# Regrouping of the adaLN modulation chunks: chunk 17 moves from the first mixer to the second, with the matching changes to unit order, PE order, DVE sums and the conv output bias

A Trainium2 kernel in raw Bass, reviewed for correctness before it was run.

## The reference

~~~python
import jax, jax.numpy as jnp
from jax import lax
import numpy as np
D_MODEL = 1024
BATCH = 1
SEQ = 256
DEPTH = 2
N_MIXERS = 2
N_ATTN_LAYERS = (DEPTH + 1) // 2
N_CONV_LAYERS = DEPTH // 2
N_HEADS = 8
QK_NOPE_DIM = 128
QK_ROPE_DIM = 64
QK_HEAD_DIM = QK_NOPE_DIM + QK_ROPE_DIM
V_HEAD_DIM = 128
Q_LORA_RANK = 768
KV_LORA_RANK = 256
ROPE_THETA = 10000.0
Q_BLOCK = 128
CONV_WIDTH = 31
CONV_DIM = D_MODEL
N_EXPERTS = 16
N_GROUPS = 4
EXPERTS_PER_GROUP = N_EXPERTS // N_GROUPS
TOP_K = 2
EXPERT_FF = 512
NORM_EPS = 1e-6
kernel_name = 'hybrid_mla_conformer_grouped_moe'
def rms_norm(x, g):
    xf = x.astype(jnp.float32)
    y = xf * lax.rsqrt(jnp.mean(xf * xf, axis=-1, keepdims=True) + NORM_EPS)
    return y.astype(x.dtype) * g
def layer_norm(x, g, b):
    xf = x.astype(jnp.float32)
    mu = jnp.mean(xf, axis=-1, keepdims=True)
    var = jnp.mean(jnp.square(xf - mu), axis=-1, keepdims=True)
    y = (xf - mu) * lax.rsqrt(var + NORM_EPS)
    return y.astype(x.dtype) * g + b
def rope(x, positions):
    half = QK_ROPE_DIM // 2
    inv_freq = 1.0 / (ROPE_THETA ** (jnp.arange(half, dtype=jnp.float32) * (2.0 / QK_ROPE_DIM)))
    ang = positions.astype(jnp.float32)[..., None] * inv_freq
    cos = jnp.cos(ang)[:, :, None, :]
    sin = jnp.sin(ang)[:, :, None, :]
    x1 = x[..., :half].astype(jnp.float32)
    x2 = x[..., half:].astype(jnp.float32)
    out = jnp.concatenate([x1 * cos - x2 * sin, x2 * cos + x1 * sin], axis=-1)
    return out.astype(x.dtype)
def causal_block_attention(q, k, v):
    b, s, h, dqk = q.shape
    nb = s // Q_BLOCK
    scale = QK_HEAD_DIM ** -0.5
    q_blocks = q.reshape(b, nb, Q_BLOCK, h, dqk).transpose(1, 0, 2, 3, 4)
    k_pos = jnp.arange(s)
    def one_block(args):
        qb, blk = args
        q_pos = blk * Q_BLOCK + jnp.arange(Q_BLOCK)
        scores = jnp.einsum('bqhd,bkhd->bhqk', qb, k, preferred_element_type=jnp.float32) * scale
        mask = k_pos[None, :] <= q_pos[:, None]
        scores = jnp.where(mask[None, None], scores, -jnp.inf)
        p = jax.nn.softmax(scores, axis=-1)
        return jnp.einsum('bhqk,bkhd->bqhd', p.astype(v.dtype), v)
    out = lax.map(one_block, (q_blocks, jnp.arange(nb)))
    return out.transpose(1, 0, 2, 3, 4).reshape(b, s, h, v.shape[-1])
def mla_mixer(h, positions, w_dqkv, q_norm_g, w_uq, kv_norm_g, w_ukv, qk_q_g, qk_k_g, w_o):
    b, s, _ = h.shape
    lat = h @ w_dqkv
    c_q = rms_norm(lat[..., :Q_LORA_RANK], q_norm_g)
    c_kv = rms_norm(lat[..., Q_LORA_RANK:Q_LORA_RANK + KV_LORA_RANK], kv_norm_g)
    k_pe = lat[..., Q_LORA_RANK + KV_LORA_RANK:]
    q = (c_q @ w_uq).reshape(b, s, N_HEADS, QK_HEAD_DIM)
    kv = (c_kv @ w_ukv).reshape(b, s, N_HEADS, QK_NOPE_DIM + V_HEAD_DIM)
    k_nope, v = kv[..., :QK_NOPE_DIM], kv[..., QK_NOPE_DIM:]
    k = jnp.concatenate([k_nope, jnp.broadcast_to(k_pe[:, :, None, :], (b, s, N_HEADS, QK_ROPE_DIM))], axis=-1)
    q = rms_norm(q, qk_q_g)
    k = rms_norm(k, qk_k_g)
    q = jnp.concatenate([q[..., :QK_NOPE_DIM], rope(q[..., QK_NOPE_DIM:], positions)], axis=-1)
    k = jnp.concatenate([k[..., :QK_NOPE_DIM], rope(k[..., QK_NOPE_DIM:], positions)], axis=-1)
    o = causal_block_attention(q, k, v)
    return o.reshape(b, s, N_HEADS * V_HEAD_DIM) @ w_o
def conformer_conv_mixer(h, pw1_w, pw1_b, dw_w, dw_b, ln_g, ln_b, pw2_w, pw2_b):
    u = h @ pw1_w + pw1_b
    u = u[..., :CONV_DIM] * jax.nn.sigmoid(u[..., CONV_DIM:])
    u = lax.conv_general_dilated(
        u, dw_w[:, None, :], window_strides=(1,), padding=[(CONV_WIDTH - 1, 0)],
        dimension_numbers=('NWC', 'WIO', 'NWC'), feature_group_count=CONV_DIM) + dw_b
    u = jax.nn.silu(layer_norm(u, ln_g, ln_b))
    return u @ pw2_w + pw2_b
def route(h, router_w, router_bias):
    b, s, _ = h.shape
    logits = jnp.einsum('bsd,de->bse', h.astype(jnp.float32), router_w.astype(jnp.float32))
    scores = jax.nn.sigmoid(logits)
    biased = scores + router_bias.astype(jnp.float32)
    grouped = biased.reshape(b, s, N_GROUPS, EXPERTS_PER_GROUP)
    group_score = jnp.sum(lax.top_k(grouped, TOP_K)[0], axis=-1)
    g_sel = jnp.argmax(group_score, axis=-1)
    g_idx = jnp.broadcast_to(g_sel[..., None, None], (b, s, 1, EXPERTS_PER_GROUP))
    in_group = jnp.take_along_axis(grouped, g_idx, axis=2)[:, :, 0, :]
    _, local_idx = lax.top_k(in_group, TOP_K)
    expert_idx = g_sel[..., None] * EXPERTS_PER_GROUP + local_idx
    w = jnp.take_along_axis(scores, expert_idx, axis=-1)
    w = w / jnp.sum(w, axis=-1, keepdims=True)
    gates = jnp.sum(jax.nn.one_hot(expert_idx, N_EXPERTS, dtype=jnp.float32) * w[..., None], axis=-2)
    return gates
def moe_ffn(h, gates, w_gate, w_up, w_down):
    out = jnp.zeros_like(h)
    for e in range(N_EXPERTS):
        a = jax.nn.silu(h @ w_gate[e]) * (h @ w_up[e])
        out = out + gates[..., e:e + 1].astype(h.dtype) * (a @ w_down[e])
    return out
def setup_inputs(seed: int = 0) -> dict:
    key = jax.random.key(seed)
    ks = jax.random.split(key, 32)
    f32 = jnp.float32
    D = D_MODEL
    def nrm(k, shape, fan_in, mult=1.0):
        return jax.random.normal(k, shape, f32) * (mult * fan_in ** -0.5)
    def gain(k, shape):
        return 1.0 + 0.05 * jax.random.normal(k, shape, f32)
    def bias(k, shape):
        return 0.01 * jax.random.normal(k, shape, f32)
    x = jax.random.normal(ks[0], (BATCH, SEQ, D), f32)
    c = jax.random.normal(ks[1], (BATCH, D), f32)
    offsets = jax.random.randint(ks[2], (BATCH, 1), 0, 1024, dtype=jnp.int32)
    positions = (offsets + jnp.arange(SEQ, dtype=jnp.int32)[None, :]).astype(jnp.int32)
    NA, NC = N_ATTN_LAYERS, N_CONV_LAYERS
    return {
        'x': x,
        'c': c,
        'positions': positions,
        'ada_w': nrm(ks[3], (DEPTH, D, 6 * D), D, 0.5),
        'ada_b': bias(ks[4], (DEPTH, 6 * D)),
        'norm1_g': gain(ks[5], (DEPTH, D)),
        'norm2_g': gain(ks[6], (DEPTH, D)),
        'mla_w_dqkv': nrm(ks[7], (NA, D, Q_LORA_RANK + KV_LORA_RANK + QK_ROPE_DIM), D),
        'mla_q_norm_g': gain(ks[8], (NA, Q_LORA_RANK)),
        'mla_w_uq': nrm(ks[9], (NA, Q_LORA_RANK, N_HEADS * QK_HEAD_DIM), Q_LORA_RANK),
        'mla_kv_norm_g': gain(ks[10], (NA, KV_LORA_RANK)),
        'mla_w_ukv': nrm(ks[11], (NA, KV_LORA_RANK, N_HEADS * (QK_NOPE_DIM + V_HEAD_DIM)), KV_LORA_RANK),
        'mla_qk_q_g': gain(ks[12], (NA, QK_HEAD_DIM)),
        'mla_qk_k_g': gain(ks[13], (NA, QK_HEAD_DIM)),
        'mla_w_o': nrm(ks[14], (NA, N_HEADS * V_HEAD_DIM, D), N_HEADS * V_HEAD_DIM),
        'conv_pw1_w': nrm(ks[15], (NC, D, 2 * CONV_DIM), D),
        'conv_pw1_b': bias(ks[16], (NC, 2 * CONV_DIM)),
        'conv_dw_w': nrm(ks[17], (NC, CONV_WIDTH, CONV_DIM), CONV_WIDTH),
        'conv_dw_b': bias(ks[18], (NC, CONV_DIM)),
        'conv_ln_g': gain(ks[19], (NC, CONV_DIM)),
        'conv_ln_b': bias(ks[20], (NC, CONV_DIM)),
        'conv_pw2_w': nrm(ks[21], (NC, CONV_DIM, D), CONV_DIM),
        'conv_pw2_b': bias(ks[22], (NC, D)),
        'router_w': nrm(ks[23], (D, N_EXPERTS), D),
        'router_bias': bias(ks[24], (N_EXPERTS,)),
        'moe_w_gate': nrm(ks[25], (DEPTH, N_EXPERTS, D, EXPERT_FF), D),
        'moe_w_up': nrm(ks[26], (DEPTH, N_EXPERTS, D, EXPERT_FF), D),
        'moe_w_down': nrm(ks[27], (DEPTH, N_EXPERTS, EXPERT_FF, D), EXPERT_FF),
    }
def reference(x, c, positions, ada_w, ada_b, norm1_g, norm2_g,
              mla_w_dqkv, mla_q_norm_g, mla_w_uq, mla_kv_norm_g, mla_w_ukv,
              mla_qk_q_g, mla_qk_k_g, mla_w_o,
              conv_pw1_w, conv_pw1_b, conv_dw_w, conv_dw_b, conv_ln_g, conv_ln_b,
              conv_pw2_w, conv_pw2_b,
              router_w, router_bias, moe_w_gate, moe_w_up, moe_w_down):
    mod_all = jnp.einsum('bd,lde->lbe', jax.nn.silu(c), ada_w) + ada_b[:, None, :]
    for i in range(DEPTH):
        shift1, scale1, gate1, shift2, scale2, gate2 = jnp.split(mod_all[i][:, None, :], 6, axis=-1)
        h = rms_norm(x, norm1_g[i]) * (1 + scale1) + shift1
        j = i // N_MIXERS
        if i % N_MIXERS == 0:
            y = mla_mixer(h, positions, mla_w_dqkv[j], mla_q_norm_g[j], mla_w_uq[j],
                          mla_kv_norm_g[j], mla_w_ukv[j], mla_qk_q_g[j], mla_qk_k_g[j], mla_w_o[j])
        else:
            y = conformer_conv_mixer(h, conv_pw1_w[j], conv_pw1_b[j], conv_dw_w[j], conv_dw_b[j],
                                     conv_ln_g[j], conv_ln_b[j], conv_pw2_w[j], conv_pw2_b[j])
        x = x + gate1 * y
        h = rms_norm(x, norm2_g[i]) * (1 + scale2) + shift2
        gates = route(h, router_w, router_bias)
        x = x + gate2 * moe_ffn(h, gates, moe_w_gate[i], moe_w_up[i], moe_w_down[i])
    return x
_drawn_inputs = setup_inputs
def setup_inputs(seed=0):
    import zlib
    import numpy as np
    out = dict(_drawn_inputs(seed))
    spreads = {}
    factors = {'mla_q_norm_g': 3.514,
     'mla_kv_norm_g': 3.592,
     'mla_qk_q_g': 3.844,
     'mla_qk_k_g': 4.864,
     'conv_pw1_b': 8.0,
     'conv_dw_b': 4.19,
     'conv_ln_g': 3.281,
     'conv_ln_b': 34.403,
     'conv_pw2_b': 24.923}
    for name, (base, spread) in spreads.items():
        noise = np.random.default_rng([zlib.crc32(name.encode()), seed]).standard_normal(out[name].shape)
        drawn = base * np.exp(spread * noise) if base else spread * noise
        out[name] = __import__('jax').numpy.asarray(drawn.astype(out[name].dtype))
    for name, factor in factors.items():
        out[name] = (out[name] * factor).astype(out[name].dtype)
    return out
~~~

## The kernel before

This version passed the check below.

Parts that the change does not touch are left out, as marked.

~~~python
from contextlib import ExitStack
import concourse.bass as bass
from concourse import mybir
P = 128
D = 1024
T = 256
KD = D // P
NT = T // P
HEADS = 8
PAIRS = HEADS // 2
NOPE = 128
ROPE = 64
QK = NOPE + ROPE
VD = 128
QR = 768
KVR = 256
KQ = QR // P
KKV = KVR // P
TAPS = 31
PADL = TAPS - 1
E = 16
GRP = 4
PER = E // GRP
FF = 512
KF = FF // P
SLOTS = 2 * T
SB = SLOTS // P
EPS = 1e-6
SCALE = float(QK) ** -0.5
RING = 3
SLOT_F = KD * 576
PIECE = 2048
PBUF = 3
MAXB = E + 3
NTAB = 2 * MAXB + 2
NWORK = 13840
PE_TAPS = 13
VC = {}
_at = 0
for _name, _n in (("norm1", 2 * KD), ("norm2", 2 * KD), ("ada_b", 2 * 48), ("q_norm", KQ), ("kv_norm", KKV),
                  ("gq_nope", 1), ("gk_nope", 1), ("gq_rope", 1), ("gk_rope", 1), ("inv_freq", 1),
                  ("pw1_b", 2 * KD), ("dw_b", KD), ("ln_g", KD), ("ln_b", KD), ("pw2_b", KD), ("c", KD),
                  ("dw_w", KD * TAPS), ("router_w", KD * E)):
    VC[_name] = _at
    _at += _n
NVEC = _at
CC = {}
# ... lines 48 to 53 left out
    _at += _n
NCON = _at
ALU = mybir.AluOpType
ACT = mybir.ActivationFunctionType
AX = mybir.AxisListType.X
F32 = mybir.dt.float32
I32 = mybir.dt.int32
F32R = mybir.dt.float32r
TWO_PI = 6.283185307179586
PI_A = 6.28125
PI_B = 0.0019350051879882812
PI_C = TWO_PI - PI_A - PI_B
MAGIC = 12582912.0
POOL_ADA = [4, 6, 8, 10, 12, 14, 16, 18, 19, 20, 22]
DVE_ADA = [a for a in range(24) if a not in POOL_ADA]
ADA_GROUPS = ((0, 4), (4, 12), (12, 19), (19, 24))
ADA_ORDER = (0, 1, 2, 3, 5, 4, 7, 6, 9, 8, 11, 10, 13, 12, 15, 14, 17, 16, 18, 19, 20, 21, 22, 23)
ADA_MIXER1 = 19
def pieces_of(u):
    return 3 if u == ("dqkv", 1) else 2
def unit_plan():
    def ada(*a):
        return [("ada", i) for i in a]
    first = ada(0, 1, 2, 3) + [("dqkv", 0), ("dqkv", 1)] + ada(4, 5) + [("ukv", 0)] + ada(6, 7) + [("uq", 0)]
    first += ada(8) + [("uq", 1)] + ada(9) + [("uq", 2)] + ada(10, 11) + [("wo", 0)] + ada(12, 13)
    first += [("wo", 1)] + ada(14, 15, 16, 17, 18)
    second = [("pw1", 0), ("pw1", 1)] + ada(19) + [("pw1", 2)] + ada(20) + [("pw1", 3)] + ada(21, 22, 23)
    second += [("pw2", 0), ("pw2", 1)]
    return first, second
def build(nc, xT, vec, con, rbias, pos, ada_w, w_dqkv, w_uq, w_ukv, w_o, pw1, pw2, w_gate, w_up, w_down, out):
    ctx = ExitStack()
    with ctx:
        def sb(name, shape, dt=F32):
            return ctx.enter_context(nc.sbuf_tensor(name, shape, dt))
        def sem(name):
            return ctx.enter_context(nc.semaphore(name))
        PS = ctx.enter_context(nc.psum_tensor("ps", [P, 8, 512], F32))
        ring = [sb(f"ring{s}", [P, SLOT_F]) for s in range(RING)]
        piece_hi = [sb(f"piece_hi{s}", [P, PIECE], F32R) for s in range(PBUF)]
        piece_lo = [sb(f"piece_lo{s}", [P, PIECE], F32R) for s in range(PBUF)]
        RX = sb("acts_split", [P, 2 * KD * T], F32R)
        XT = sb("XT", [P, KD, T])
        hT = sb("hT", [P, KD, T])
        V = sb("vecs", [P, NVEC])
        C = sb("consts", [P, NCON])
        rb = sb("router_bias", [P, E])
        mods = sb("mods", [P, 2, 48])
        gsc = sb("norm_gain", [P, 4, KD])
        sc = sb("silu_c", [P, KD])
# ... lines 103 to 107 left out
        WORK = sb("work", [P, NWORK])
# ... lines 109 to 155 left out
        diag = view(7424, 2, PE_TAPS, P)
        gate_bias = view(7424 + 2 * PE_TAPS * P, KD)
        hflat = hT[:].rearrange("p k t -> p (k t)")
        def ada_acc(a):
            if a in POOL_ADA:
                return pool_acc[:, POOL_ADA.index(a) % 2, :]
            b = DVE_ADA.index(a) % 2
            return WORK[:, 9472 + 512 * b:9472 + 512 * b + 512] if a < 4 else hflat[:, 512 * b:512 * b + 512]
        def vcol(name, i=0, n=1):
            return V[:, VC[name] + i:VC[name] + i + n]
        def con_(name, n=P, at=0, rows=P):
            return C[0:rows, CC[name] + at:CC[name] + at + n]
        ident, ones = con_("ident"), con_("ones")
        LT = range(2)
# ... lines 170 to 176 left out
        ada_summed, ada_pooled = sems("ada_summed ada_pooled")
        silu_c, ada_done, ada_rows, ada_turned, ada_stored, mods_ready = sems(
            "silu_c ada_done ada_rows ada_turned ada_stored mods_ready")
        dve_seq, pool_seq, eps_ready = sems("dve_seq pool_seq eps_ready")
        resid = sem("residual_updated")
        norm_sq, norm_sum, norm_root, norm_scaled, h_ready, xh_ready, xl_ready = sems(
# ... lines 183 to 209 left out
        def unit_shape(kind, i):
            if kind == "dqkv":
                return (KD, (512, 576)[i])
            return {"ada": (KD, 512), "ukv": (2, 2048), "uq": (KQ, 512), "wo": (KD, 512), "pw1": (KD, 512),
                    "pw2": (KD, 512)}[kind]
        def unit_ap(kind, i):
            k, n = unit_shape(kind, i)
            return ring[at_of[(kind, i)] % RING][:, 0:k * n].rearrange("p (k n) -> p k n", n=n)
        def unit_source(kind, i):
            if kind == "ada":
                l, j = divmod(i, 12)
                return ada_w[l].rearrange("(k p) n -> p k n", p=P)[:, :, j * 512:(j + 1) * 512]
            w = {"dqkv": w_dqkv, "ukv": w_ukv, "uq": w_uq, "wo": w_o, "pw1": pw1, "pw2": pw2}[kind]
            w = w.rearrange("(k p) n -> p k n", p=P)
            n = unit_shape(kind, i)[1]
# ... lines 225 to 258 left out
        WHY = "computed from at most 512 picks of 16 experts"
# ... lines 260 to 272 left out
        HTOK_BANKS = (5, 6, 4, 3)
        CONV_BANKS = (5, 6, 4, 5)
        block = ctx.enter_context(nc.Block())
        @block.sync
        def _(sp):
# ... lines 278 to 284 left out
            def mixer_units(mx):
# ... lines 286 to 288 left out
                for n, (kind, i) in enumerate(units[mx]):
# ... lines 290 to 301 left out
                    if not mx and n == 0:
                        sp.dma_start(XT[:], xT).then_inc(x_in, 16)
                        sp.dma_start(C[:], con).then_inc(con_in, 16)
                        sp.dma_start(posi, pos).then_inc(pos_in, 16)
# ... lines 306 to 348 left out
            for k in range(0, KD, 2):
                sp.wait_ge(resid, 3 * KD + k + 2)
                sp.dma_start(out[:, k:k + 2, :], XT[:, k:k + 2, :]).then_inc(stored, 16)
            sp.wait_ge(stored, 16 * (KD // 2))
        def wait_unit(eng, mx, u):
# ... lines 354 to 358 left out
        def _(pe):
# ... lines 360 to 365 left out
            def ada(i):
                a = ADA_ORDER[i]
                if a in POOL_ADA:
                    pe.wait_ge(ada_pooled, POOL_ADA.index(a) + 1)
                else:
                    pe.wait_ge(ada_summed, DVE_ADA.index(a) + 1)
                group = [g for g, (first, _) in enumerate(ADA_GROUPS) if first == i]
                if group and group[0]:
# ... lines 374 to 379 left out
                else:
                    first, end = ADA_GROUPS[g]
                    ins = mm(PS[0:HEADS, 7, :], con_("hsel", HEADS, HEADS * (a - first)), ada_acc(a),
                             start=(i == first), stop=(i == end - 1))
                ins.then_inc(ada_done, 1)
            def ada_turn(g):
                pe.wait_ge(ada_rows, g)
# ... lines 387 to 519 left out
            def attn_values(h):
# ... lines 521 to 534 left out
                mm(b[:, P:T], vt[:, 1, h * VD:(h + 1) * VD], pt[:, T:T + P], start=False,
                   stop=True).then_inc(o_done, 1)
            def project(mx, first, free):
                for i in range(4):
                    if mx == 0 and i in (1, 2):
                        ada(11 + i)
                    if mx == 1 and i == 3:
                        ada_turn(3)
                    _, hi, lo, _, _ = mixer_piece(mx, first + i)
                    piece_in(2 * mx, first + i)
                    for m in range(2):
                        for k in range(KD):
# ... lines 547 to 580 left out
                        ada_turn(1)
                attn_values(HEADS - 1)
                project(0, 13, lambda k: pe.wait_ge(ol_ready, k + 1))
            def conv(c):
                pe.wait_ge(diag_ready, c + 1)
                pe.wait_ge(glu_ready, c + 1)
                if c == 6:
                    pe.wait_ge(conv_ready, 1)
                at = (c % 2) * T
                for j in range(PE_TAPS):
                    ins = mm(PS[:, CONV_BANKS[c // 2], at:at + T], diag[:, c % 2, j, :], upad[:, c, j:j + T], start=(j == 0),
                             stop=(j == PE_TAPS - 1))
                ins.then_inc(conv_pe, 1)
            def mixer1():
                norm_sums(2)
                for n in range(8):
                    i, half = divmod(n, 2)
                    _, hi, lo, _, _ = mixer_piece(1, n)
                    piece_in(2, n)
                    b = n % 4
                    if n >= 4:
                        pe.wait_ge(glu_ready, 2 * (i - 1))
                    for m in range(2):
                        for k in range(KD):
                            if n == 0 and m == 0:
                                pe.wait_ge(xl_ready, 4 + k // 2 + 1)
                            ins = mm3(PS[:, b, m * T:(m + 1) * T],
                                      (hi[:, k, m * P:(m + 1) * P], lo[:, k, m * P:(m + 1) * P]),
                                      (xh[:, k, :], xl[:, k, :]), k == 0, k == KD - 1)
                    ins.then_inc(glu_done, 1)
                    pe.wait_ge(glu_done, n + 1)
# ... lines 612 to 622 left out
                for k in range(KD):
                    pe.wait_ge(conv_ready, max(k // 2, 1) + 1)
                    ins = mm(PS[:, 6, 0:T], ones, cacc[:, k, :], start=(k == 0), stop=(k == KD - 1))
                ins.then_inc(ln_sum, 1)
                for k in range(KD):
                    pe.wait_ge(ln_sq, k // 2 + 1)
                    ins = mm(PS[:, 5, 0:T], ones, sq[:, k, :], start=(k == 0), stop=(k == KD - 1))
                ins.then_inc(ln_var, 1)
                for i in (21, 22, 23):
                    ada(i)
                project(1, 8, lambda k: pe.wait_ge(xl_ready, 8 + k // 2 + 1))
            def moe(l):
                ph, n = 2 * l + 1, 2 * l + 1
                norm_sums(n)
                if l == 0:
                    for i in (14, 15, 16):
                        ada(i)
                for t in range(NT):
                    for k in range(KD):
                        if t == 0:
                            pe.wait_ge(h_ready, 8 * n + k + 1)
                        ins = mm(PS[:, 0, t * E:(t + 1) * E], hT[:, k, t * P:(t + 1) * P],
                                 vcol("router_w", k * E, E), start=(k == 0), stop=(k == KD - 1))
                ins.then_inc(logits_done, 1)
                for i in range(4):
                    t, half = divmod(i, 2)
                    for j in range(4):
                        ins = tr(PS[:, HTOK_BANKS[i], j * P:(j + 1) * P],
                                 hT[:, half * 4 + j, t * P:(t + 1) * P], ident)
                    ins.then_inc(htok_done, 1)
                pe.wait_ge(picks_ready, l + 1)
                picks = [small[:, 256 + t * E:256 + (t + 1) * E] for t in range(NT)]
                b = PS[:, 1, :]
                mm(b[:, 0:E], con_("before"), picks[0], start=True, stop=True)
                mm(b[:, E:2 * E], con_("before"), picks[1], start=True, stop=False)
                mm(b[:, E:2 * E], ones, picks[0], start=False, stop=True)
                for t in range(NT):
                    ins = mm(b[0:E, 64:64 + P], picks[t], ones, start=(t == 0), stop=(t == NT - 1))
                ins.then_inc(counts_done, 1)
                if l == 0:
                    ada(17)
                pe.wait_ge(count_rows, l + 1)
                c16, n16 = small[0:E, 512:512 + P], small[0:E, 640:641]
                b = PS[:, 2, :]
                mm(b[:, 0:E], c16, con_("tri16", E, 0, E), start=True, stop=True)
                mm(b[0:E, 64:65], con_("tri16", E, 0, E), c16[:, 0:1], start=True, stop=True)
                mm(b[0:E, 65:66], con_("tri16", E, 0, E), n16, start=True, stop=True).then_inc(offs_done, 1)
                pe.wait_ge(htokl_ready, 4 * l + 4)
                banks = (5, 6, 4, 0)
                for k in range(KD):
                    if k == 0:
                        pe.wait_ge(perm_ready, 2 * l + NT)
                    if k >= 4:
                        pe.wait_ge(gather_stored, 8 * l + k - 3)
                    if k == 4:
                        pe.wait_ge(slots_ready, l + 1)
# ... lines 679 to 689 left out
                def y_turn(j):
                    pe.wait_ge(y_stored[l], nth(j, 2))
                    for half in range(2):
# ... lines 693 to 695 left out
                        ins.then_inc(ytt_done[l], 1)
                def gate_up(j, first, second=False):
                    pe.wait_ge(hcl_ready[l], nth(j))
                    if not first:
                        pe.wait_ge(silu_done[l], nth(j, 1, -1))
                    for i in range(8):
                        u, q = divmod(i, 4)
                        if i == 1 and not first:
                            act_turn(after(j, -1))
                        if i == 6 and not (first or second):
                            y_turn(after(j, -2))
                        _, hi, lo = moe_piece(j, i)
# ... lines 708 to 736 left out
                    if s % 2:
                        ins.then_inc(wpt_done, 1)
                gate_up((None, 2), False, True)
                down((None, 2), (None, 1))
                with pe.Fori(0, inner + 1) as r:
                    gate_up((r, 3), False)
                    down((r, 3), (r, 2))
                final = (inner, 3)
                act_turn(final)
                y_turn(after(final, -1))
                down(after(final), final, True)
                pe.wait_ge(yta_stored[l], nth(final, 1, -1))
                pe.wait_ge(ytd_stored[l], nth(final, 1, -1))
                y_turn(final)
                if l == 0:
                    ada(18)
                    ada_turn(2)
                pe.wait_ge(yta_stored[l], nth(final))
                pe.wait_ge(ytd_stored[l], nth(final))
                for i in range(8):
                    s, half = divmod(i, 2)
                    if i >= 2:
                        pe.wait_ge(ysl_stored, 8 * l + i - 1)
                    for j in range(4):
                        k = half * 4 + j
                        ins = tr(PS[:, 5 + i % 2, j * P:(j + 1) * P], yT[:, k, s * P:(s + 1) * P], ident)
                    ins.then_inc(ysl_done, 1)
                pe.wait_ge(ysl_stored, 8 * l + 8)
                for k in range(KD):
                    for s in range(SB):
                        ins = mm(PS[:, k // 2, (k % 2) * T:(k % 2 + 1) * T], ysl[:, s, k * P:(k + 1) * P],
# ... lines 768 to 775 left out
        def _(act_e):
            A = nc.scalar.activation
            act_e.wait_ge(eps_ready, 2)
            act_e.wait_ge(vec_in, 16)
            A(sc[:], vcol("c", 0, KD), ACT.Silu).then_inc(silu_c, 1)
            def norm(n):
                if n == 2:
                    for i in range(PBUF):
                        hi(1, i)
                for i in range(4):
                    if n == 0:
                        act_e.wait_ge(x_in, 16)
                    else:
                        act_e.wait_ge(resid, KD * (n - 1) + 2 * i + 2)
                    A(norm_squares(n)[:, 2 * i:2 * i + 2, :], XT[:, 2 * i:2 * i + 2, :], ACT.Square).then_inc(norm_sq, 1)
                act_e.wait_ge(norm_sum, n + 1)
                A(root[:, 0:T], PS[:, 4, 0:T], ACT.Sqrt, bias=eps[:, 0:1], scale=1.0 / D).then_inc(norm_root, 1)
# ... lines 793 to 800 left out
                for k in range(KD):
                    if k % 2 == 0 and n % 2 == 0 and k:
                        split_pair(hT, h_ready, KD * n, k // 2 - 1)
                    act_e.wait_ge(norm_scaled, 4 * n + k // 2 + 1)
                    A(hT[:, k, :], hT[:, k, :], ACT.Identity, bias=mods[:, l, 24 * w + k:24 * w + k + 1],
                      scale=gsc[:, n, k:k + 1]).then_inc(h_ready, 1)
                if n % 2 == 0:
# ... lines 808 to 833 left out
            def ada_row_copy(g):
                act_e.wait_ge(ada_done, ADA_GROUPS[g][1])
                A(root[0:HEADS, :], PS[0:HEADS, 7, :], ACT.Copy).then_inc(ada_rows, 1)
            def two(b):
# ... lines 838 to 846 left out
            def store_k(n, pair):
                act_e.wait_ge(item_done, n + 1)
                ks = slice(2 * pair, 2 * pair + 2)
                if n == 5:
                    act_e.wait_ge(lat_sum, 1)
                A(kn[:, ks, :], two(n % 4), ACT.Identity, scale=vcol("gk_nope"))
                A(sq[:, ks, :], two(n % 4), ACT.Square).then_inc(item_stored, 1)
            def store_v(n, t, half):
                act_e.wait_ge(item_done, n + 1)
                A(vt[:, t, half * 512:(half + 1) * 512], PS[:, n % 4, :], ACT.Copy).then_inc(item_stored, 1)
            def store_q(i):
# ... lines 858 to 862 left out
                dst, s, gain = ((qn[:, 2 * g:2 * g + 2, :], sq[:, 2 * g:2 * g + 2, :], "gq_nope") if i < 4 else
                                (qr[:, 2 * g:2 * g + 2, :], sq_rope[:, 2 * g:2 * g + 2, :], "gq_rope"))
                A(dst, two(n % 4), ACT.Identity, scale=vcol(gain))
                A(s, two(n % 4), ACT.Square).then_inc(item_stored, 1)
            def mixer0():
# ... lines 868 to 926 left out
            def mixer1():
                norm(2)
                hi(1, 3)
                for i in range(4):
# ... lines 931 to 935 left out
                    for a in range(2):
# ... lines 937 to 939 left out
                        A(sig[:, c % 4, :], PS[:, (2 * i + 1) % 4, a * T:(a + 1) * T], ACT.Sigmoid,
                          bias=vcol("pw1_b", KD + c)).then_inc(glu_sig, 1)
                for n in range(8, 11):
                    hi(1, n)
# ... lines 944 to 950 left out
                for k in range(KD):
                    act_e.wait_ge(ln_scaled, k // 2 + 1)
                    A(cacc[:, k, :], cacc[:, k, :], ACT.Silu, bias=vcol("ln_b", k),
                      scale=vcol("ln_g", k)).then_inc(ln_silu, 1)
                    if k % 2:
                        split_pair(cacc, ln_silu, 0, k // 2)
                ada_row_copy(3)
                hi(1, 11)
            def moe(l):
# ... lines 960 to 995 left out
                def ahead(j, i, last=False):
                    hi_m(l, after(j), i, last)
                    hi_m(l, after(j), i + 1, last)
                def step(j, second=False, last=False):
                    hi_m(l, j, 4)
                    hi_m(l, j, 5)
                    act_high(after(j, -1))
                    hi_m(l, j, 6)
                    hi_m(l, j, 7)
                    if not second:
                        act_e.wait_ge(act_ready[l], nth(j, 1, -1))
                    silu(j)
                    hi_m(l, j, 8)
                    hi_m(l, j, 9)
                    if not second:
                        y_out(after(j, -2))
                    hi_m(l, j, 10)
# ... lines 1013 to 1030 left out
                act_e.wait_ge(act_ready[l], 1)
                step((None, 2), second=True)
                act_e.wait_ge(wpt_stored, 2 * l + 2)
                with act_e.Fori(0, inner) as r:
# ... lines 1035 to 1054 left out
        def _(pool):
            nc.gpsimd.memset(eps[:, 0:1], EPS).then_inc(eps_ready, 1)
            nc.gpsimd.memset(eps[:, 1:2], TWO_PI / 4).then_inc(eps_ready, 1)
            seq = [0]
            def step(ins):
                seq[0] += 1
                ins.then_inc(pool_seq, 1)
                pool.wait_ge(pool_seq, seq[0])
            def ada(mx, a):
                wait_unit(pool, mx, ("ada", a))
                n = POOL_ADA.index(a)
                if n >= 2:
                    pool.wait_ge(ada_done, ADA_ORDER.index(POOL_ADA[n - 2]) + 1)
                w = unit_ap("ada", a)
                acc, tmp = ada_acc(a), pool_acc[:, 2, :]
# ... lines 1070 to 1083 left out
            for c in range(KD):
                if c >= 2:
                    pool.wait_ge(conv_pe, c - 1)
                for j in range(PE_TAPS):
                    ins = nc.gpsimd.tensor_scalar(diag[:, c % 2, j, :], ident, vcol("dw_w", c * TAPS + j), 1.0,
                                                  ALU.mult, ALU.mult)
                ins.then_inc(diag_ready, 1)
# ... lines 1091 to 1093 left out
        def _(dve):
            v = nc.vector
            seq = [0]
            def tick(ins):
                seq[0] += 1
                ins.then_inc(dve_seq, 1)
            def step(ins):
                tick(ins)
                dve.wait_ge(dve_seq, seq[0])
            def bc(ap, shape):
                return ap.to_broadcast(shape)
            def ada_sum(mx, a):
                wait_unit(dve, mx, ("ada", a))
                if a == 0:
                    dve.wait_ge(silu_c, 1)
                n = DVE_ADA.index(a)
                if n >= 2 and a != 5:
                    dve.wait_ge(ada_done, ADA_ORDER.index(DVE_ADA[n - 2]) + 1)
                w, acc = unit_ap("ada", a), ada_acc(a)
                step(v.tensor_scalar(acc, w[:, 0, :], sc[:, 0:1], None, ALU.mult))
# ... lines 1114 to 1121 left out
            def ada_store(g):
                a, b = ADA_GROUPS[g]
                dst, sums = mods[:].rearrange("p l c -> p (l c)")[:, 4 * a:4 * b], PS[:, 7, 4 * a:4 * b]
                bias = vcol("ada_b", 4 * a, 4 * (b - a))
                dve.wait_ge(ada_done, b)
                if g:
                    dve.wait_ge(ada_turned, g)
                    sums = PS[:, 7, 0:4 * HEADS].rearrange("p (m r) -> p r m", r=HEADS)[:, 0:b - a, :]
                    dst, bias = (x.rearrange("p (r m) -> p r m", m=4) for x in (dst, bias))
                v.tensor_tensor(dst, sums, bias, ALU.add).then_inc(ada_stored, 1)
                dve.wait_ge(ada_stored, g + 1)
            def mods_for(n):
                l, w = divmod(n, 2)
                v.scalar_tensor_tensor(out=gsc[:, n, :], in0=mods[:, l, 24 * w + 8:24 * w + 16], scalar=1.0,
                                       in1=vcol(("norm1", "norm2")[w], KD * l, KD), op0=ALU.add,
                                       op1=ALU.mult).then_inc(mods_ready, 1)
            def norm(n):
                dve.wait_ge(norm_root, n + 1)
                step(v.reciprocal(rstd[:, 0:T], root[:, 0:T]))
                if n == 1:
                    dve.wait_ge(ada_done, ADA_ORDER.index(17) + 1)
                for i in range(4):
                    ks = slice(2 * i, 2 * i + 2)
                    v.tensor_tensor(hT[:, ks, :], XT[:, ks, :], bc(rstd[:, 0:T].unsqueeze(1), [P, 2, T]),
                                    ALU.mult).then_inc(norm_scaled, 1)
            def split_x(src, his, base, signal, order=(0, 1, 2, 3)):
                for n, i in enumerate(order):
                    dve.wait_ge(his, base + n + 1)
                    ks = slice(2 * i, 2 * i + 2)
                    v.tensor_tensor(xl[:, ks, :], src[:, ks, :], xh[:, ks, :].bitcast(F32),
                                    ALU.subtract).then_inc(signal, 1)
            def lo(mx, n):
                raw, h, l_, u, j = mixer_piece(mx, n)
                dve.wait_ge(hi_ready[2 * mx], n + 1)
                v.tensor_tensor(l_, raw, h.bitcast(F32), ALU.subtract).then_inc(lo_ready[2 * mx], 1)
                if j == pieces_of(u) - 1:
                    dve.wait_ge(lo_ready[2 * mx], n + 1)
                    dve.sem_inc(raw_used[mx], 1)
            def residual(bank, k, gate):
                at = (k % 2) * T
                return v.scalar_tensor_tensor(out=XT[:, k, :], in0=PS[:, bank, at:at + T], scalar=gate,
                                              in1=XT[:, k, :], op0=ALU.mult, op1=ALU.add)
            def rope_tables():
                dve.wait_ge(pos_in, 16)
                dve.wait_ge(vec_in, 16)
                ang, n = ropetmp[:, 0, :], ropetmp[:, 1, :]
                step(v.tensor_copy(sin_t, posi))
                step(v.tensor_scalar(ang, sin_t, vcol("inv_freq"), None, ALU.mult))
                step(v.tensor_scalar(n, ang, 1.0 / TWO_PI, MAGIC, ALU.mult, ALU.add))
                step(v.tensor_scalar(n, n, MAGIC, None, ALU.subtract))
# ... lines 1172 to 1177 left out
            def latents():
                dve.wait_ge(item_stored, 5)
                dve.wait_ge(angles, 2)
                v.tensor_scalar(ropetmp[:, 1, :], latT[:, 8, :], vcol("gk_rope"), None,
                                ALU.mult).then_inc(kpe_scaled, 1)
                dve.wait_ge(lat_root, 1)
                step(v.reciprocal(rstd[:, T:2 * T], root[:, T:2 * T]))
                for m in (6, 7, 0, 1, 2, 3, 4, 5):
                    if m == 0:
                        dve.wait_ge(lat_root, 2)
                        step(v.reciprocal(rstd[:, 0:T], root[:, 0:T]))
                    g = vcol("q_norm", m) if m < KQ else vcol("kv_norm", m - KQ)
                    r = rstd[:, 0:T] if m < KQ else rstd[:, T:2 * T]
                    ins = v.scalar_tensor_tensor(out=latT[:, m, :], in0=latT[:, m, :], scalar=g, in1=r, op0=ALU.mult,
# ... lines 1192 to 1250 left out
            def mixer0():
                ada_sum(0, 0)
                ada_sum(0, 1)
                norm(0)
                ada_sum(0, 2)
                ada_sum(0, 3)
                ada_store(0)
                mods_for(0)
# ... lines 1259 to 1264 left out
                for n in range(2, 5):
                    lo(0, n)
                ada_sum(0, 5)
                for n in range(5, 7):
                    lo(0, n)
                latents()
                ada_sum(0, 7)
                for n in range(7, 9):
                    lo(0, n)
# ... lines 1274 to 1277 left out
                for n in range(9, 11):
                    lo(0, n)
                ada_sum(0, 9)
                for n in range(11, 13):
                    lo(0, n)
                ada_sum(0, 11)
                dve.wait_ge(bc_used, PAIRS)
                queries()
# ... lines 1286 to 1289 left out
                    normalise(h)
                    if h == 1:
                        lo(0, 13)
                        lo(0, 14)
                    if h == 4:
                        ada_store(1)
                        mods_for(1)
                o_low(HEADS - 1)
                ada_sum(0, 13)
                lo(0, 15)
                lo(0, 16)
                ada_sum(0, 15)
                for k in range(KD):
                    dve.wait_ge(proj_done[0], k // 2 + 1)
                    residual(k // 2, k, mods[:, 0, 16 + k:17 + k]).then_inc(resid, 1)
                    if k == 1:
                        ada_sum(0, 17)
            def conv_pair(i):
                cs = (2 * i, 2 * i + 1)
                for c in cs:
                    a = c % 2
                    dve.wait_ge(glu_sig, c + 1)
                    v.scalar_tensor_tensor(out=upad[:, c, PADL:], in0=PS[:, (2 * i) % 4, a * T:(a + 1) * T],
                                           scalar=vcol("pw1_b", c), in1=sig[:, c % 4, :], op0=ALU.add,
                                           op1=ALU.mult).then_inc(glu_ready, 1)
                dve.wait_ge(glu_ready, cs[1] + 1)
                for c in cs:
                    j = PE_TAPS
                    tick(v.tensor_scalar(cacc[:, c, :], upad[:, c, j:j + T], vcol("dw_w", c * TAPS + j),
                                         vcol("dw_b", c), ALU.mult, ALU.add))
                for j in range(PE_TAPS + 1, TAPS):
                    for c in cs:
                        dve.wait_ge(dve_seq, seq[0] - 1)
                        tick(v.scalar_tensor_tensor(out=cacc[:, c, :], in0=upad[:, c, j:j + T],
                                                    scalar=vcol("dw_w", c * TAPS + j), in1=cacc[:, c, :],
                                                    op0=ALU.mult, op1=ALU.add))
                dve.wait_ge(dve_seq, seq[0])
            def conv_finish(i):
                dve.wait_ge(conv_pe, 2 * i + 2)
                ks = slice(2 * i, 2 * i + 2)
                v.tensor_tensor(cacc[:, ks, :], cacc[:, ks, :],
                                PS[:, CONV_BANKS[i], :].rearrange("p (a t) -> p a t", t=T),
                                ALU.add).then_inc(conv_ready, 1)
            def mixer1():
                for n in range(PBUF):
                    lo(1, n)
                ada_store(2)
                mods_for(2)
                for k in range(KD):
                    dve.wait_ge(moe_done, k // 2 + 1)
                    residual(k // 2, k, mods[:, 0, 40 + k:41 + k]).then_inc(resid, 1)
                step(v.memset(upad[:, :, 0:PADL], 0.0))
                norm(2)
                split_x(hT, xh_ready, 4, xl_ready)
                lo(1, 3)
                for i in range(4):
                    if i in (1, 2):
                        lo(1, 2 * i + 2)
                        lo(1, 2 * i + 3)
                    if i == 3:
                        ada_sum(1, 21)
                    conv_pair(i)
                    if i:
                        conv_finish(i - 1)
                ada_sum(1, 23)
                conv_finish(3)
                for n in range(8, 11):
                    lo(1, n)
                step(v.tensor_tensor(gate_bias, mods[:, 1, 16:24], vcol("pw2_b", 0, KD), ALU.mult))
                dve.wait_ge(ln_mean, 1)
                for i in range(4):
                    ks = slice(2 * i, 2 * i + 2)
                    v.tensor_tensor(cacc[:, ks, :], cacc[:, ks, :], bc(rstd[:, T:2 * T].unsqueeze(1), [P, 2, T]),
                                    ALU.subtract).then_inc(ln_centred, 1)
                for k in range(KD):
                    tick(v.tensor_scalar(XT[:, k, :], XT[:, k, :], gate_bias[:, k:k + 1], None, ALU.add))
                dve.wait_ge(ln_root, 1)
                step(v.reciprocal(rstd[:, 0:T], root[:, 0:T]))
                for i in range(4):
                    ks = slice(2 * i, 2 * i + 2)
                    v.tensor_tensor(cacc[:, ks, :], cacc[:, ks, :], bc(rstd[:, 0:T].unsqueeze(1), [P, 2, T]),
                                    ALU.mult).then_inc(ln_scaled, 1)
                split_x(cacc, xh_ready, 8, xl_ready)
                lo(1, 11)
                ada_store(3)
                mods_for(3)
                for k in range(KD):
                    dve.wait_ge(proj_done[1], k // 2 + 1)
                    residual(k // 2, k, mods[:, 1, 16 + k:17 + k]).then_inc(resid, 1)
            def lo_m(l, j, i, end=False):
                ph = 2 * l + 1
                raw, h, l_ = moe_piece(j, i, end)
                dve.wait_ge(hi_ready[ph], upto(j, i))
                v.tensor_tensor(l_, raw, h.bitcast(F32), ALU.subtract).then_inc(lo_ready[ph], 1)
            def route(l):
                def buf(at, *shape):
                    n = 1
                    for s_ in shape:
                        n *= s_
                    b = small[:, at:at + n]
                    return b if len(shape) == 1 else b.rearrange("p (a b) -> p a b", b=shape[1])
                G8 = NT * GRP
# ... lines 1392 to 1492 left out
            def moe(l):
# ... lines 1494 to 1519 left out
                def multiply(j):
                    dve.wait_ge(silu_done[l], nth(j))
                    dve.wait_ge(piece_used[ph], upto(j, 7))
                    v.tensor_tensor(act, PS[:, 1, :], sg, ALU.mult).then_inc(act_ready[l], 1)
                def moe_step(j, second=False, last=False):
                    lo_m(l, j, 4)
                    lo_m(l, j, 5)
                    act_low(after(j, -1))
                    for i in (6, 7, 8, 9):
                        lo_m(l, j, i)
                    if not second:
                        y_out(after(j, -2))
                    lo_m(l, j, 10)
# ... lines 1533 to 1549 left out
                for i in range(2):
                    dve.wait_ge(wpt_done, 2 * l + i + 1)
                    v.tensor_copy(wpT[:, 2 * i:2 * i + 2, :], PS[:, 5 + i, :].rearrange("p (s t) -> p s t", t=T)
                                  ).then_inc(wpt_stored, 1)
                moe_step((None, 2), second=True)
                with dve.Fori(0, inner) as r:
                    moe_step((r, 3))
# ... lines 1557 to 1561 left out
                for k in range(KD if l else 0):
                    dve.wait_ge(moe_done, 4 * l + k // 2 + 1)
                    residual(k // 2, k, mods[:, l, 40 + k:41 + k]).then_inc(resid, 1)
            mixer0()
            moe(0)
            mixer1()
            moe(1)
def kernel(**inputs):
# ... lines 1570 to 1580 left out
    vec = np.concatenate([
# ... lines 1582 to 1584 left out
        np.tile(inv_freq, 4).reshape(P, 1),
# ... lines 1586 to 1603 left out
    hsel = np.tile(np.eye(HEADS).reshape(1, -1), (P, 1))
    kpesel = np.tile((i < ROPE)[:, None], (1, HEADS))
    psel = np.concatenate([head[None, :] == 2 * g + (i[:, None] >= ROPE) for g in range(PAIRS)], axis=1)
    con = np.concatenate([
        np.eye(P), np.ones((P, P)), i[:, None] < i[None, :],
        np.concatenate([causal, np.zeros((P, P)), causal], axis=1), rot,
        np.tile(np.arange(1, SLOTS + 1)[None, :], (P, 1)), hsel, kpesel, psel, tri16,
        np.tile(np.array([4, 3, 2, 1, 4, 3, 2, 1])[None, :], (P, 1)), np.tile(tri4, (P, 1)),
# ... lines 1612 to 1614 left out
    arrays = {
# ... lines 1616 to 1618 left out
        "rbias": np.tile(f["router_bias"][None, :], (P, 1)),
        "pos": np.tile(f["positions"], (P, 1)),
# ... lines 1621 to 1633 left out
    for name in arrays:
        arrays[name] = np.ascontiguousarray(arrays[name])
        args.append(nc.dram_tensor(name, arrays[name].shape, mybir.dt.from_np(arrays[name].dtype),
                                   kind="ExternalInput").ap())
    out = nc.dram_tensor("out", (P, KD, T), F32, kind="ExternalOutput").ap()
# ... lines 1639 to 1643 left out
~~~

## The change

The change takes the DVE sum of modulation chunk 17 out of the first mixer's residual loop and places it at the start of the second mixer, where DVE would otherwise wait for the end of the first MoE. The third group shrinks to chunks 12 to 16, which still give shift1 and scale1 of layer 1, and the last group grows to chunks 17 to 23. Half of layer 1's gate1 now arrives with the last group, so the `gate_bias` product and its addition to `XT` move behind `ada_store(3)`. The order tables, ring unit lists and waits that protect the accumulators in `hT` follow.

~~~diff
--- before.py
+++ after.py
@@ -65,20 +65,20 @@
 PI_C = TWO_PI - PI_A - PI_B
 MAGIC = 12582912.0
 POOL_ADA = [4, 6, 8, 10, 12, 14, 16, 18, 19, 20, 22]
 DVE_ADA = [a for a in range(24) if a not in POOL_ADA]
-ADA_GROUPS = ((0, 4), (4, 12), (12, 19), (19, 24))
-ADA_ORDER = (0, 1, 2, 3, 5, 4, 7, 6, 9, 8, 11, 10, 13, 12, 15, 14, 17, 16, 18, 19, 20, 21, 22, 23)
+ADA_GROUPS = ((0, 4), (4, 12), (12, 17), (17, 24))
+ADA_ORDER = (0, 1, 2, 3, 5, 4, 7, 6, 9, 8, 11, 10, 13, 12, 15, 14, 16, 17, 18, 19, 20, 21, 22, 23)
 ADA_MIXER1 = 19
 def pieces_of(u):
     return 3 if u == ("dqkv", 1) else 2
 def unit_plan():
     def ada(*a):
         return [("ada", i) for i in a]
     first = ada(0, 1, 2, 3) + [("dqkv", 0), ("dqkv", 1)] + ada(4, 5) + [("ukv", 0)] + ada(6, 7) + [("uq", 0)]
     first += ada(8) + [("uq", 1)] + ada(9) + [("uq", 2)] + ada(10, 11) + [("wo", 0)] + ada(12, 13)
-    first += [("wo", 1)] + ada(14, 15, 16, 17, 18)
-    second = [("pw1", 0), ("pw1", 1)] + ada(19) + [("pw1", 2)] + ada(20) + [("pw1", 3)] + ada(21, 22, 23)
+    first += [("wo", 1)] + ada(14, 15, 16, 18)
+    second = [("pw1", 0), ("pw1", 1)] + ada(17, 19) + [("pw1", 2)] + ada(20) + [("pw1", 3)] + ada(21, 22, 23)
     second += [("pw2", 0), ("pw2", 1)]
     return first, second
 def build(nc, xT, vec, con, rbias, pos, ada_w, w_dqkv, w_uq, w_ukv, w_o, pw1, pw2, w_gate, w_up, w_down, out):
     ctx = ExitStack()
@@ -592,8 +592,10 @@
                              stop=(j == PE_TAPS - 1))
                 ins.then_inc(conv_pe, 1)
             def mixer1():
                 norm_sums(2)
+                ada(17)
+                ada(18)
                 for n in range(8):
                     i, half = divmod(n, 2)
                     _, hi, lo, _, _ = mixer_piece(1, n)
                     piece_in(2, n)
@@ -634,10 +636,10 @@
             def moe(l):
                 ph, n = 2 * l + 1, 2 * l + 1
                 norm_sums(n)
                 if l == 0:
-                    for i in (14, 15, 16):
-                        ada(i)
+                    ada(14)
+                    ada(15)
                 for t in range(NT):
                     for k in range(KD):
                         if t == 0:
                             pe.wait_ge(h_ready, 8 * n + k + 1)
@@ -659,9 +661,9 @@
                 for t in range(NT):
                     ins = mm(b[0:E, 64:64 + P], picks[t], ones, start=(t == 0), stop=(t == NT - 1))
                 ins.then_inc(counts_done, 1)
                 if l == 0:
-                    ada(17)
+                    ada(16)
                 pe.wait_ge(count_rows, l + 1)
                 c16, n16 = small[0:E, 512:512 + P], small[0:E, 640:641]
                 b = PS[:, 2, :]
                 mm(b[:, 0:E], c16, con_("tri16", E, 0, E), start=True, stop=True)
@@ -748,9 +750,8 @@
                 pe.wait_ge(yta_stored[l], nth(final, 1, -1))
                 pe.wait_ge(ytd_stored[l], nth(final, 1, -1))
                 y_turn(final)
                 if l == 0:
-                    ada(18)
                     ada_turn(2)
                 pe.wait_ge(yta_stored[l], nth(final))
                 pe.wait_ge(ytd_stored[l], nth(final))
                 for i in range(8):
@@ -1137,10 +1138,10 @@
                                        op1=ALU.mult).then_inc(mods_ready, 1)
             def norm(n):
                 dve.wait_ge(norm_root, n + 1)
                 step(v.reciprocal(rstd[:, 0:T], root[:, 0:T]))
-                if n == 1:
-                    dve.wait_ge(ada_done, ADA_ORDER.index(17) + 1)
+                if n in (1, 2):
+                    dve.wait_ge(ada_done, ADA_ORDER.index(15 if n == 1 else 17) + 1)
                 for i in range(4):
                     ks = slice(2 * i, 2 * i + 2)
                     v.tensor_tensor(hT[:, ks, :], XT[:, ks, :], bc(rstd[:, 0:T].unsqueeze(1), [P, 2, T]),
                                     ALU.mult).then_inc(norm_scaled, 1)
@@ -1301,10 +1302,8 @@
                 ada_sum(0, 15)
                 for k in range(KD):
                     dve.wait_ge(proj_done[0], k // 2 + 1)
                     residual(k // 2, k, mods[:, 0, 16 + k:17 + k]).then_inc(resid, 1)
-                    if k == 1:
-                        ada_sum(0, 17)
             def conv_pair(i):
                 cs = (2 * i, 2 * i + 1)
                 for c in cs:
                     a = c % 2
@@ -1332,8 +1331,9 @@
                                 ALU.add).then_inc(conv_ready, 1)
             def mixer1():
                 for n in range(PBUF):
                     lo(1, n)
+                ada_sum(1, 17)
                 ada_store(2)
                 mods_for(2)
                 for k in range(KD):
                     dve.wait_ge(moe_done, k // 2 + 1)
@@ -1354,16 +1354,13 @@
                 ada_sum(1, 23)
                 conv_finish(3)
                 for n in range(8, 11):
                     lo(1, n)
-                step(v.tensor_tensor(gate_bias, mods[:, 1, 16:24], vcol("pw2_b", 0, KD), ALU.mult))
                 dve.wait_ge(ln_mean, 1)
                 for i in range(4):
                     ks = slice(2 * i, 2 * i + 2)
                     v.tensor_tensor(cacc[:, ks, :], cacc[:, ks, :], bc(rstd[:, T:2 * T].unsqueeze(1), [P, 2, T]),
                                     ALU.subtract).then_inc(ln_centred, 1)
-                for k in range(KD):
-                    tick(v.tensor_scalar(XT[:, k, :], XT[:, k, :], gate_bias[:, k:k + 1], None, ALU.add))
                 dve.wait_ge(ln_root, 1)
                 step(v.reciprocal(rstd[:, 0:T], root[:, 0:T]))
                 for i in range(4):
                     ks = slice(2 * i, 2 * i + 2)
@@ -1372,8 +1369,12 @@
                 split_x(cacc, xh_ready, 8, xl_ready)
                 lo(1, 11)
                 ada_store(3)
                 mods_for(3)
+                step(v.tensor_tensor(gate_bias, mods[:, 1, 16:24], vcol("pw2_b", 0, KD), ALU.mult))
+                for k in range(KD):
+                    tick(v.tensor_scalar(XT[:, k, :], XT[:, k, :], gate_bias[:, k:k + 1], None, ALU.add))
+                dve.wait_ge(dve_seq, seq[0])
                 for k in range(KD):
                     dve.wait_ge(proj_done[1], k // 2 + 1)
                     residual(k // 2, k, mods[:, 1, 16 + k:17 + k]).then_inc(resid, 1)
             def lo_m(l, j, i, end=False):
~~~

## The check

The check is the build for the chip, then a run in the instruction-level simulator with its race detector on. The run must end, and the outputs must be finite and agree with the reference within bounds. The ways it can end:

A. it passes
B. a data race: two accesses to the same memory (SBUF, PSUM or DRAM) that nothing orders, a PSUM bank conflict among them
C. a semaphore race: a wait that different increments can meet, or an increment or clear that is not ordered with a wait and can change what the wait sees
D. deadlock or hang: instructions wait on each other for ever, whether the build finds the cycle, the simulator stops, or the run times out
E. NaN or inf turns up in an output or on the way
F. wrong values: finite, but they differ from the reference by more than the check allows
G. a read of memory that was never written or still holds another tile's data, or an access out of bounds
H. the build refuses the kernel: no space, an operand or instruction that the hardware rules do not allow, or a check of the builder such as low-precision accumulation
I. the chip stops the program with an error

## The review, before the run

**Group tables.** Positions 12..16 of `ADA_ORDER` hold 13, 12, 15, 14, 16, and positions 17..23 hold 17..23. Both match the new groups. Group sizes 5 and 7 fit the eight `hsel` columns and the slice `[:, 0:b - a, :]`. PE still calls positions in order: 12, 13 in `project`, 14, 15, 16 in `moe(0)`, then 17, 18 in `mixer1`.

**Consumers of mods.** `mods_for(2)` needs columns 8:16 of layer 1 (chunks 14, 15) and ACT needs 0:8 (chunks 12, 13). Both are in group 2. `gate_bias` needs 16:24, whose second half is now in group 3, and it follows `ada_store(3)`, which waits for its own store. The `XT` additions are ticked, and `dve.wait_ge(dve_seq, seq[0])` precedes `residual`. `gate_bias` sits at WORK 10752..10759, just past `diag`, and its last reads complete before any new `resid` increment.

**Bank 7.** Group 2 closes at position 16, and `ada_row_copy(2)` now needs 17 instead of 19, which only relaxes it. `ada(17)` reopens the bank after `norm_sums(2)`. That is behind the squares, the residuals and DVE's `ada_store(2)`, so the store's read is ordered before the start flag clears the bank. The visible mixer 1 code uses banks 0 to 6 otherwise.

**PE/DVE cycle.** `ada(17)` needs `ada_summed >= 11`, which DVE produces before the residuals. `norm(2)` waits for `ada_done >= 18`, which PE reaches after `norm_sums(2)` without needing `norm_scaled`. `ada(18)` needs `ada_pooled >= 8`; Pool starts chunk 18 at `ada_done >= 16`, reached early in `moe(0)`. Pool's chunk 20 waits for 19, now reached in mixer 1 before any convolution. No cycle appears.

**Ring.** Mixer 0 now has 26 units and mixer 1 has 12. In mixer 1:
- chunk 17 takes slot 2
- chunk 19 takes slot 0, after `pw1` 0
- `pw1` 2 takes slot 1, after `lo(1, 3)`
- chunk 20 takes slot 2, after chunk 17 is summed

From there each unit waits for the same predecessor as before. `lo(1, 3)` needs only PE's first piece, so the later `pw1` 2 load costs time, not progress. The slot hand-over to the MoE is not shown, but the old lists had 27 and 11 units, so it already handled a length that is not a multiple of three. `moe_piece` takes no layer argument, so the MoE slots are fixed.

**ADA_MIXER1 stays 19.** As a split of Pool's chunks it is right: 18 in mixer 0, 19 in mixer 1. Its uses are not shown. If it also counted DVE sums that must finish before the MoE loads, chunk 17 would hang the loads.

**Least trusted: the accumulator of chunk 17.** `DVE_ADA.index(17)` is 10, so it occupies `hflat[:, 0:512]`, which is `hT[:, 0:2, :]`, from the tail of `moe(0)` until `ada(17)`. The MoE's visible `hT` readers, logits and `htok` transposes, finish long before. DVE's overwrite in `norm(2)` is guarded by the new wait, and at `n == 1` the count of 15 covers chunks 13 and 15. Chunk 23 reuses the slot only after `ada_done >= 18`.

The open point is `norm_squares(2)`, whose definition is left out. If it aliases `hT`, ACT overwrites the sum before PE reads it, fully ordered, and gate1 comes out finite but wrong. `norm_squares(1)` cannot alias `hT`, because chunks 15 and 17 already lived there across norm 1. The new code copies that arrangement, but the function depends on n, so this is not proof.

**Numerics.** The order of the `XT` addition relative to the residual is unchanged.

A 0.60, B 0.06, C 0.02, D 0.08, E 0.01, F 0.19, G 0.02, H 0.01, I 0.01.

Forecast: A.

## The result

The version failed with a data race.

~~~text
RaceCondition: Single-core race (core 0)
READ(ring1) without proper synchronization with prior op WRITE(ring1) that updates landed2_1 to 64, but this READ only waited on landed2_1 >= 32. The prior op is SDMA packets on HWDGE queue of SP (qSPDynamicHW) engines 0,1,2,3,4,5,6,7,8,9,10,11,12,13,14,15 (#134 on engine 0).
Prior Instruction I-284 :  SP DMACopy out=[dt.float32@ring1_set+256:[[4608, 128], [512, 8], [1, 256]]] in=[dt.float32@pw1_set+1536:[[2048, 128], [262144, 8], [1, 256]]] queue=qSPDynamicHW mode=Copy oob_is_err=True cce_op=AluOpType.bypass single_packet=False ant_dge_precooked=True  update:S[landed2_1]+=16
Current Instruction I-4241 : ACT Activation wait:S[piece_used2]>=1 out=[dt.float32r@piece_hi0_set:[[2048, 128], [1, 2048]]] in=[dt.float32@ring1_set+256:[[4608, 128], [512, 8], [1, 256]], 0, 1, 0] func=ActivationFunctionType.Copy  update:S[hi_ready2]++1
~~~

## The repair

A later version passed the same check. Against the failing version:

~~~diff
--- before.py
+++ after.py
@@ -71,19 +71,19 @@
 ADA_MIXER1 = 19
 def pieces_of(u):
     return 3 if u == ("dqkv", 1) else 2
 def unit_plan():
     def ada(*a):
         return [("ada", i) for i in a]
     first = ada(0, 1, 2, 3) + [("dqkv", 0), ("dqkv", 1)] + ada(4, 5) + [("ukv", 0)] + ada(6, 7) + [("uq", 0)]
     first += ada(8) + [("uq", 1)] + ada(9) + [("uq", 2)] + ada(10, 11) + [("wo", 0)] + ada(12, 13)
     first += [("wo", 1)] + ada(14, 15, 16, 18)
-    second = [("pw1", 0), ("pw1", 1)] + ada(17, 19) + [("pw1", 2)] + ada(20) + [("pw1", 3)] + ada(21, 22, 23)
+    second = [("pw1", 0)] + ada(17) + [("pw1", 1)] + ada(19) + [("pw1", 2)] + ada(20) + [("pw1", 3)] + ada(21, 22, 23)
     second += [("pw2", 0), ("pw2", 1)]
     return first, second
 def build(nc, xT, vec, con, rbias, pos, ada_w, w_dqkv, w_uq, w_ukv, w_o, pw1, pw2, w_gate, w_up, w_down, out):
     ctx = ExitStack()
     with ctx:
         def sb(name, shape, dt=F32):
             return ctx.enter_context(nc.sbuf_tensor(name, shape, dt))
         def sem(name):
             return ctx.enter_context(nc.semaphore(name))
@@ -1324,21 +1324,22 @@
                                                     op0=ALU.mult, op1=ALU.add))
                 dve.wait_ge(dve_seq, seq[0])
             def conv_finish(i):
                 dve.wait_ge(conv_pe, 2 * i + 2)
                 ks = slice(2 * i, 2 * i + 2)
                 v.tensor_tensor(cacc[:, ks, :], cacc[:, ks, :],
                                 PS[:, CONV_BANKS[i], :].rearrange("p (a t) -> p a t", t=T),
                                 ALU.add).then_inc(conv_ready, 1)
             def mixer1():
-                for n in range(PBUF):
-                    lo(1, n)
+                lo(1, 0)
+                lo(1, 1)
                 ada_sum(1, 17)
+                lo(1, 2)
                 ada_store(2)
                 mods_for(2)
                 for k in range(KD):
                     dve.wait_ge(moe_done, k // 2 + 1)
                     residual(k // 2, k, mods[:, 0, 40 + k:41 + k]).then_inc(resid, 1)
                 step(v.memset(upad[:, :, 0:PADL], 0.0))
                 norm(2)
                 split_x(hT, xh_ready, 4, xl_ready)
                 lo(1, 3)
~~~

## Which parts matter

Each of these was run through the same check:

- only the part of the repair at lines 80 to 80 (from `second = [("pw1", 0), ("pw1", 1)] + ada(17, 19) + [("pw1", 2)] + ada(2`) of the failing version: passed the check
- only the part of the repair at lines 1333 to 1336 (from `for n in range(PBUF):`) of the failing version: failed with a data race ("RaceCondition: Single-core race (core 0) / WRITE(ring1) without proper synchronization with prior op READ(ring1) which is Activation instruction #454, but this WRITE is only synchronized with Activation instructions through #453. The current op is SDMA packets on HWDGE queue of SP (qSPDynamicHW) engines 0,1,2,3,4,5,6,7,8,9,10,11,12,13,14,15 (#133 on engine 0). / Prior Instruction I-4203 : ACT Activation wait:S[piece_used1]>=R[Activation_tmp_4200] out=[dt.float32r@piece_hi2_set:[[2048, 128], [1, 2048]]] in=[dt.float32@ring1_set:[[4608, 128], [512, 8], [1,")

## Why

Mixer 1's ring hands out slots by a unit's position in `second`, modulo `RING = 3`. In the failing list the first five units are:

| Position | Unit | Slot |
|---|---|---|
| 0 | `pw1` 0 | 0 |
| 1 | `pw1` 1 | 1 |
| 2 | chunk 17 | 2 |
| 3 | chunk 19 | 0 |
| 4 | `pw1` 2 | 1 |

So `pw1` 2 overwrites `pw1` 1.

The tool's message fits this. The DMA reads `pw1` from column 1536 into columns 256 and up of the unit. 1536 is 1024 + 2 · 256, the gate half of unit 2 if each unit pairs 256 value columns with 256 gate columns. Unit 1 takes `landed2_1` to 32 with two DMAs of 16, and the second DMA of unit 2 takes it to 64. The read goes from `ring1` at offset 256 into `piece_hi0`, which is piece 3: the gate half of `pw1` 1, issued by ACT's `hi(1, 3)` after `norm(2)`. On `landed2_1` that read waits only for unit 1's 32, because unit 2 was never meant to be there yet.

The load came early because the release is a bare count. DVE frees a weight unit with `dve.sem_inc(raw_used[mx], 1)`: one semaphore per mixer, with no slot or unit in it. Such a count tells SP which units are free if DVE finishes its units in list order. The failing list gives `pw1` 0, `pw1` 1, chunk 17. The DVE code finishes them in another order:
- `lo(1, 1)` frees `pw1` 0, count 1.
- `lo(1, 2)` is only the first half of `pw1` 1 and frees nothing.
- `ada_sum(1, 17)` frees chunk 17, count 2.
- `lo(1, 3)`, after `norm(2)`, frees `pw1` 1, count 3.

SP, waiting for two releases before reloading slot 1, gets the second from chunk 17 while the gate half of `pw1` 1 is unread. In the old list chunk 19 followed `pw1` 1. It belongs to Pool, so the DVE order and the list agreed.

The cure is the unit list: `[("pw1", 0)] + ada(17) + [("pw1", 1)] + ada(19)`. DVE's order of completion, `pw1` 0, chunk 17, `pw1` 1, is now the list order. `pw1` 2 still takes slot 1, but its predecessor there is chunk 17, and count 2 means exactly that chunk. This line alone passed. It restores the ordering rather than hiding it.

Moving `lo(1, 2)` behind `ada_sum(1, 17)` is not needed. Alone it failed, one piece earlier: count 2 now precedes `lo(1, 2)` as well, so the write into `ring1` is unordered even with ACT's read into `piece_hi2`, piece 2. With the new list it only matches DVE's order to the load order, so DVE need not wait for `pw1` 1 before summing chunk 17.

Delaying chunk 17 until after `lo(1, 3)` would not serve (not run). `norm(2)` waits for PE's `ada(17)`, and `lo(1, 3)` follows `norm(2)`.

SP's wait and the release inside `ada_sum` are left out of the listing. That `ada_sum` increments `raw_used`, and that SP waits for a count of DVE units in list order, is inferred from `lo`, the two messages and the runs of the parts.

## On a chip

It would very likely do harm on a chip: `pw1` 2 is released before `norm(2)`, so `hi(1, 3)` and `lo(1, 3)` could split its gate columns in place of those of `pw1` 1, giving finite but wrong values. This rests on the code's order and on the Trainium skill's "DMA: Bandwidth & Descriptors", which says that DMA engines do not wait on semaphores and that any wait happens on the issuing sequencer beforehand. It was not run on a chip.

## The review in hindsight

The review forecast A and gave B 0.06. The step that went wrong is "`pw1` 2 takes slot 1, after `lo(1, 3)`". The slot was counted correctly, but it was assumed that SP waits for that particular unit. The visible line `dve.sem_inc(raw_used[mx], 1)` shows one counter per mixer, which carries no identity.

The later sentence, "From there each unit waits for the same predecessor as before", holds for the ring positions from `pw1` 3 on. The SP wait and the end of `ada_sum` are left out, so the fault could not be proved from the listing, but the suspicion could be raised. `second` lists `("pw1", 1)` before chunk 17, while DVE's `mixer1` calls `ada_sum(1, 17)` before `lo(1, 3)`. Writing the DVE units of both lists side by side shows the swap at the second release. The review's own counting of `ada_done` against `ADA_ORDER` is the same test; it was not applied to `raw_used`.

The suspicions it rated highest, the accumulator of chunk 17 in `hT` and `ADA_MIXER1`, are untouched by the repair, and the repaired version passed.

## What to carry to other kernels

Where buffers are released through one counting semaphore, write down the order in which the consumer finishes its units and compare it with the order in which the loader assumes them; a count says how many are free, not which. Repeat this whenever a unit is inserted into a load list or a consumer call is moved, since each list can look right alone. Where a unit read in several pieces is released at its last piece, as here, take its place in the order from that piece.
